# A change to a kernel

A Trainium2 kernel in raw Bass. Each change is traced through the code before it is run; then its result is given, and at the end why.

## The inputs

From the reference program:

~~~python
D_MODEL = 1024
BATCH = 1
SEQ = 512
DEPTH = 2
N_MIXERS = 2
N_GLA_LAYERS = (DEPTH + 1) // 2
N_SWA_LAYERS = DEPTH // 2
GLA_HEADS = 4
GLA_DK = D_MODEL // 2
GLA_DV = D_MODEL
GLA_HK = GLA_DK // GLA_HEADS
GLA_HV = GLA_DV // GLA_HEADS
GLA_GATE_RANK = 16
GLA_GATE_NORMALIZER = 16.0
GLA_CHUNK = 64
GLA_IN = 2 * GLA_DK + 2 * GLA_DV + GLA_GATE_RANK
SWA_HEAD_DIM = 64
SWA_Q_HEADS = D_MODEL // SWA_HEAD_DIM
SWA_GROUP = 8
SWA_KV_HEADS = SWA_Q_HEADS // SWA_GROUP
SWA_WINDOW = 128
SWA_BLOCK = SWA_WINDOW
SWA_IN = (SWA_Q_HEADS + 2 * SWA_KV_HEADS) * SWA_HEAD_DIM
D_FF = 4 * D_MODEL
NORM_EPS = 1e-6
POOL_WINDOWS = (2, 4, 8, 16)
POOL_GROUP = D_MODEL // 8
POOL_WIDTH = POOL_GROUP * len(POOL_WINDOWS)
SSM_D_INNER = D_MODEL
SSM_HEAD_DIM = 64
SSM_HEADS = SSM_D_INNER // SSM_HEAD_DIM
SSM_GROUPS = 2
SSM_STATE = 128
SSM_CONV = 4
SSM_CHUNK = 128
SSM_CONV_DIM = SSM_D_INNER + 2 * SSM_GROUPS * SSM_STATE
EVEN_IN = POOL_WIDTH + SSM_D_INNER + SSM_CONV_DIM + SSM_HEADS
def setup_inputs(seed=0):
    out = dict(first_inputs(seed))
    for name, value in second_inputs(seed + 1).items():
        if name != "x":
            out[name + "_2"] = value
    return out
def setup_inputs(seed=0):
    import zlib
    import numpy as np
    out = dict(_drawn_inputs(seed))
    spreads = {}
    factors = {'gla_b_gate_up': 8.0,
     'swa_sinks': 7.274,
     'pool_scale_2': 3.714,
     'conv_b_2': 8.0,
     'd_skip_2': 8.0,
     'ssm_norm_w_2': 4.522,
     'q_norm_w_2': 8.0,
     'kv_norm_w_2': 5.023,
     'fgate_b_2': 29.944}
    for name, (base, spread) in spreads.items():
        noise = np.random.default_rng([zlib.crc32(name.encode()), seed]).standard_normal(out[name].shape)
        drawn = base * np.exp(spread * noise) if base else spread * noise
        out[name] = __import__('jax').numpy.asarray(drawn.astype(out[name].dtype))
    for name, factor in factors.items():
        out[name] = (out[name] * factor).astype(out[name].dtype)
    return out
~~~

## The kernel

This version passes the check below. Parts that the changes do not touch are left out, as marked.

~~~python
import itertools
from contextlib import ExitStack
from dataclasses import dataclass
import numpy as np
import concourse.bass as bass
from concourse import mybir
F32 = mybir.dt.float32
F32R = mybir.dt.float32r
U32 = mybir.dt.uint32
BF16 = mybir.dt.bfloat16
ALU = mybir.AluOpType
ACT = mybir.ActivationFunctionType
AX = mybir.AxisListType.X
P = 128
# ... lines 15 to 21 left out
TAIL = 6
# ... lines 23 to 26 left out
V_MIXPRE, V_MLPPRE, V_BQ, V_BK, V_BV, V_PSC, V_CW, V_CB, V_SN, V_QN, V_KN = 0, 16, 32, 40, 41, 42, 46, 94, 106, 114, 118
# ... lines 28 to 45 left out
    half = 16
# ... lines 47 to 58 left out
        self.sem, self.n, self.at = sem, 0, {}
    def tick(self, *key, by=1):
        self.n += by
        if key:
            self.at[key] = self.n
        return by
    def name(self, *key):
        self.at[key] = self.n
# ... lines 67 to 69 left out
    def wait_ge(self, sig, *key):
        value = sig.n if not key else sig.at[key] if self.counted else sig.at.get(key, 0)
        if self.passed.get(sig, 0) < value:
            self.passed[sig] = value
            self.e.wait_ge(sig.sem, value)
# ... lines 75 to 80 left out
def program(nc, d, out):
    with ExitStack() as ctx:
# ... lines 83 to 98 left out
        AH = sb("AH", [P, 8, T], F32R)
        al_off = base[0]
        AL = sb("AL", [P, 8, T], F32R)
# ... lines 102 to 110 left out
        Y = sb("Y", [P, NT, D])
        tb_off = base[0]
        TB = sb("TB", [P, 2, D])
# ... lines 114 to 216 left out
        mm = Sig(ctx.enter_context(nc.semaphore("matmul_done")))
        sc = Sig(ctx.enter_context(nc.semaphore("scalar_done")))
        ve = Sig(ctx.enter_context(nc.semaphore("vector_done")))
# ... lines 220 to 229 left out
        BA, BB = [0, 1, 2, 3], [4, 5, 6, 7]
        AHL = [(AH[:, k, :], AL[:, k, :]) for k in range(8)]
# ... lines 232 to 236 left out
        def cols(w, c0, n):
            return lambda kc: [(0, n, w[kc * P:(kc + 1) * P, c0:c0 + n])]
        def row(ap, n):
            return ap.rearrange("(o n) -> o n", o=1).broadcast_to((P, n))
        def vcol(c):
            return VC[:, c:c + 1]
        def stc(k, t):
            return ST[:, 96 + 4 * k + t:97 + 4 * k + t]
        def y_tile(t, kc):
# ... lines 246 to 274 left out
        def weight_hi(e, w, i):
# ... lines 276 to 280 left out
            if i in mixed:
                source, *at = mixed[i]
                w.wait_ge(*at)
                e.activation(WH[:, s, 0:n], source, ACT.Copy).then_inc(hi.sem, hi.tick(i))
                return
            w.wait_ge(landed[s], i)
            e.activation(WH[:, s, 0:n], WS[:, s, 0:n], ACT.Copy).then_inc(hi.sem, hi.tick(i))
# ... lines 288 to 293 left out
                e.tensor_tensor(blocks(WH[:, s, 0:384])[:, :, 32:48], blocks(WS[:, s, 0:384])[:, :, 32:48],
                                blocks(WH[:, s, 0:384].bitcast(F32))[:, :, 32:48], ALU.subtract).then_inc(lo.sem, lo.tick(i))
                return
            source = mixed[i][0] if i in mixed else WS[:, s, 0:n]
            e.tensor_tensor(WL[:, s, 0:n], source, WH[:, s, 0:n].bitcast(F32), ALU.subtract).then_inc(lo.sem, lo.tick(i))
        def weight_steps(put, e, w, name, nk, k0=0):
            for kc in range(k0, nk):
                put(e, w, first[name] + kc + NS)
                yield kc
        def gemm(e, w, name, kind, src, nk, xs, banks, ready, held, mw=P, head=None, tail=0, late=False):
            if name not in first:
                first[name] = len(stream)
                stream.extend(src(kc) for kc in range(nk))
            i0 = first[name]
            def one(kc, m, weight, x, cs=slice(0, T), start=False, stop=False):
                s, n, b = (i0 + kc) % NS, width(i0 + kc), banks[m]
                if kind == "F":
                    return e.matmul(PS[b][0:mw, cs], weight[:, s, m * mw:(m + 1) * mw], x[:, cs], start=start, stop=stop,
                                    skip_group_check=head is not None)
                return e.matmul(PS[b][:, 0:n], x[:, m * P:(m + 1) * P], weight[:, s, 0:n], start=start, stop=stop,
                                skip_group_check=head is not None)
# ... lines 315 to 326 left out
            if head is not None:
                k0 = HEAD
                for half in range(2):
# ... lines 330 to 332 left out
                    ms = range(count(0)) if kind == "F" else (2 * half, 2 * half + 1)
                    for kcs in (range(HEAD - 2), range(HEAD - 2, HEAD)):
                        for kc in kcs:
                            w.wait_ge(hi, i0 + kc)
                            for at in ready(kc, half, False):
                                w.wait_ge(*at)
                            for m in ms:
                                if kc == 0 and held.get(banks[m]):
                                    w.wait_ge(*held[banks[m]])
                                one(kc, m, WH, xs[kc][0], cs, start=kc == 0 and (kind == "T" or half == 0))
                        for kc in kcs:
                            for at in ready(kc, half):
                                w.wait_ge(*at)
                            for m in ms:
                                one(kc, m, WH, xs[kc][1], cs)
                for kc in range(HEAD):
                    w.wait_ge(lo, i0 + kc)
                    for m in range(count(kc)):
                        q = one(kc, m, WL, xs[kc][0])
# ... lines 352 to 354 left out
            for kc in range(k0, k1):
# ... lines 356 to 363 left out
                for k, m in turns:
                    if k == 0 and held.get(banks[m]):
                        w.wait_ge(*held[banks[m]])
                    q = three(k, m)
                    if k == nk - 1:
                        q.then_inc(mm.sem, mm.tick("done", name, m))
# ... lines 370 to 374 left out
            for m in range(count(k1) if tail else 0):
                for kc in range(k1, nk):
# ... lines 377 to 380 left out
                    if kc == 0 and held.get(banks[m]):
                        w.wait_ge(*held[banks[m]])
                    q = three(kc, m)
                    if kc == nk - 1:
                        q.then_inc(mm.sem, mm.tick("done", name, m))
# ... lines 386 to 390 left out
        def narrow(e, w, name, src, b, xs, ready, held):
# ... lines 392 to 400 left out
            for kc in range(8):
                for half in range(2):
                    for at in ready(kc, half):
                        w.wait_ge(*at)
                for x in xs[kc]:
                    q = e.matmul(PS[b][:, :], WH[:, i % NS, 48 * kc:48 * kc + P], x, start=kc == 0 and x is xs[0][0],
                                 stop=kc == 7 and x is xs[7][1])
            q.then_inc(mm.sem, mm.tick("done", name, 0))
            mm.name("used", i)
# ... lines 410 to 420 stand in the diff
                        q = e.transpose(PS[b][:, (2 * c + t) * P:(2 * c + t + 1) * P], src(2 * half + t, 2 * j + c), IDENT)
                q.then_inc(mm.sem, mm.tick("feat", name, half, j))
                held[b] = (ve, "feat", name, half, 2 * j + 1)
        def act_feat(e, w, name, half, banks, gain, free, js=range(4)):
            hs = slice(256 * half, 256 * half + 256)
            for j in js:
                p = PS[banks[j]]
                w.wait_ge(mm, "feat", name, half, j)
                for at in free:
# ... lines 430 to 446 stand in the diff
                    e.tensor_tensor(AL[:, 2 * j:2 * j + 2, hs], p[:, :].rearrange("p (c n) -> p c n", c=2),
                                    AH[:, 2 * j:2 * j + 2, hs].bitcast(F32), ALU.subtract).then_inc(
                                        ve.sem, ve.tick("feat", name, half, 2 * j))
                    ve.name("feat", name, half, 2 * j + 1)
# ... lines 451 to 461 stand in the diff
        def dve_norm_mid(e, w, name, t):
            w.wait_ge(sc, "sq", name, t)
            e.tensor_scalar(stc(6, t), stc(5, t), 1.0 / D, 1e-6, ALU.mult, ALU.add).then_inc(
                ve.sem, ve.tick("ms", name, t))
        def pool_norm_mid(e, w, name, t):
            w.wait_ge(ve, "ms", name, t)
            e.tensor_tensor(stc(7, t), stc(6, t), CK[:, C_PW:C_PW + 1], ALU.pow).then_inc(
                po.sem, po.tick("rstd", name, t))
        def dve_norm_out(e, w, name, t):
            w.wait_ge(po, "rstd", name, t)
            for z in range(2) if t == 3 else [0]:
                c = slice(512 * z, 512 * z + 512) if t == 3 else slice(0, D)
                e.tensor_scalar(Y[:, t, c], X[:, t, c], stc(7, t), None, ALU.mult).then_inc(
                    ve.sem, ve.tick("hn", name, t, z))
            ve.name("hn", name, t, 1)
            ve.name("hn", name, t)
        def pe_rms_close(e, w, name, wsrc, nk, xs, ready, held, evict="sum", head=None, fill=None):
# ... lines 479 to 486 left out
        def act_put(e, w, name, t, cg, b, other):
            if other is None:
                w.wait_ge(mm, "done", f"{name}.{cg}", t)
                w.wait_ge(sc)
                e.activation(JUNK[:, 0:512], PS[b][:, :], ACT.Square, accum_out=stc(cg, t)).then_inc(
                    sc.sem, sc.tick("psq", name, t, cg))
            else:
                w.wait_ge(ve, "sum", name, t, cg)
                w.wait_ge(sc)
                q = TB[:, t // 2, (t % 2) * 512:(t % 2) * 512 + 512]
# ... lines 497 to 508 stand in the diff
            w.wait_ge(*at)
# ... lines 510 to 515 stand in the diff
        def dve_mean0(e, w, name, t):
            w.wait_ge(sc, "psq", name, t, 0)
            e.tensor_scalar(stc(2, t), stc(0, t), 1.0 / D, 1e-6, ALU.mult, ALU.add).then_inc(
                ve.sem, ve.tick("mean0", name, t))
        def dve_mean1(e, w, name, t):
            w.wait_ge(sc, "psq", name, t, 1)
            w.wait_ge(ve, "mean0", name, t)
            e.scalar_tensor_tensor(stc(3, t), stc(1, t), 1.0 / D, stc(2, t), ALU.mult, ALU.add).then_inc(
                ve.sem, ve.tick("mean", name, t))
# ... lines 525 to 528 left out
        def dve_add(e, w, name, t, by_halves=False):
            w.wait_ge(po, "prstd", name, t)
            w.wait_ge(ve, "put", name, t, 1)
            for z in range(2) if by_halves else [0]:
                c = slice(512 * z, 512 * z + 512) if by_halves else slice(0, D)
                e.scalar_tensor_tensor(X[:, t, c], Y[:, t, c], stc(4, t), X[:, t, c], ALU.mult, ALU.add).then_inc(
                    ve.sem, ve.tick("x", name, t, z))
            ve.name("x", name, t, 1)
            ve.name("x", name, t)
        def act_rms_close(e, w, name, nk, other, gain, normed, free, head=None):
# ... lines 539 to 552 left out
            late = weight_steps(weight_hi, e, w, name + ".1", nk, nk - TAIL)
            for _ in range(5):
                next(late)
            if other is None:
                act_put(e, w, name, 3, 1, BA[3], other)
                act_feat(e, w, name, 0, BA, gain, free, [0])
            else:
                run(late)
                act_feat(e, w, name, 0, BA, gain, free, [0])
                act_put(e, w, name, 3, 1, BA[3], other)
# ... lines 563 to 570 stand in the diff
            for t in range(NT):
                dve_put(e, w, name, t, 0, BB[t], other, w_row, wtok)
                dve_mean0(e, w, name, t)
            def fit(t):
                dve_put(e, w, name, t, 1, BA[t], other, w_row, wtok)
                dve_mean1(e, w, name, t)
            fit(0)
            dve_add(e, w, name, 0)
            fit(1)
            if normed:
                dve_norm_mid(e, w, name, 0)
# ... lines 582 to 608 stand in the diff
            pool_rstd(e, w, name, 0)
# ... lines 610 to 618 stand in the diff
                pool_norm_mid(e, w, name, 3)
            w.wait_ge(ve, "hn" if normed else "x", name, 3)
            run(weight_steps(weight_lo, e, w, name + ".1", nk, nk - TAIL))
        def pe_ln_close(e, w, name, wsrc, nk, xs, ready, held, b0, b1, late=False):
            steps = gemm(e, w, name + ".0", "T", wsrc(0), nk, xs, b0, ready, held, late=late)
# ... lines 624 to 631 left out
        def dve_ln_put(e, w, name, t, cg, b, scale):
# ... lines 633 to 636 left out
            e.scalar_tensor_tensor(o, o, scale, PS[b][:, :], ALU.mult, ALU.add).then_inc(
# ... lines 638 to 658 left out
        def dve_ln_last(e, w, name, b0, b1, g, b_, gtok):
            banks = (b0[3], b1[3])
# ... lines 661 to 695 left out
        def dve_ln_close(e, w, name, b0, b1, scale, g, b_, gtok, free, last=False):
# ... lines 697 to 718 left out
        def act_ln_close(e, w, name, nk, b1, free, last=False):
            yield from weight_steps(weight_hi, e, w, name + ".0", nk)
            run(weight_steps(weight_hi, e, w, name + ".1", nk - TAIL))
            late = weight_steps(weight_hi, e, w, name + ".1", nk, nk - TAIL)
# ... lines 723 to 729 left out
            else:
# ... lines 731 to 733 left out
                e.activation(X[:, 2, :], X[:, 2, :], ACT.Copy, scale=ST[:, 78:79]).then_inc(
# ... lines 735 to 832 left out
                    q.then_inc(mm.sem, mm.tick("done", part, m))
# ... lines 834 to 874 left out
        def act_op(e, w, D, q):
# ... lines 876 to 881 left out
            e.activation(D.oh[:, q % 2, :, :], source, ACT.Copy).then_inc(sc.sem, sc.tick("op", D.name, q))
# ... lines 883 to 940 left out
        def dve_summed(e, w, D, q, banks):
            p = PRODUCTS[q % 7]
            pair, (t0, cg) = banks[2:4] if p in ("p7", "p4", "p2") else banks[0:2], PLACE[p]
            for z in range(2):
# ... lines 945 to 952 left out
                else:
                    e.scalar_tensor_tensor(y, y, D.scale, b[:, :], ALU.mult, ALU.add).then_inc(
# ... lines 955 to 968 left out
        def dve_period(e, w, D, c, groups, order, closed, banks, split=None):
            late = None
            for kind, k in walk(8 * len(groups), order):
                if kind == "up" and k == 14 and split is not None:
                    split()
                if late is not None:
                    dve_summed(e, w, D, late, banks)
                    dve_op(e, w, D, late + 2)
                    late = None
                if kind == "product":
                    late = 7 * c + k
# ... lines 980 to 984 left out
        def pool_period(e, w, D, c, groups, order):
            for kind, k in walk(8 * len(groups), order):
# ... lines 987 to 989 left out
                else:
                    weight_lo(e, w, first[f"{D.name}.up{groups[k // 8]}", k % 8] + NS)
        MLP = [Down(f"mlp{j}", d["mlp_w_down"][j], hM, hOH, hOL, 3, "squared", (mm, "feat", ("gla.out", "swa.out")[j], 1, 3),
                    Y, None) for j in range(2)]
        MLP_PERIODS = (((2, 3), WIDE), ((4, 5), WIDE), ((6, 7), EARLY))
        def mlp_banks(c):
            return (BB, BA) if c == 0 else (BA, BB)
        def period_banks(c, o=0):
            return ((BB, BA), (BA, BB))[(c + o) % 2]
        def pe_mlp(e, w, name, layer, ready, held, mid):
            D, up = MLP[layer], d["mlp_w_up"][layer]
            def group(g, b, head=None):
                run(gemm(e, w, f"{name}.up{g}", "F", cols(up, g * 512, 512), 8, AHL, b, ready, held, head=head))
            def closed(g, b):
                for m in range(4):
                    held[b[m]] = (sc, "relu", name, 4 * g + m)
            group(0, BB, mid)
            closed(0, BB)
            group(1, BA)
            closed(1, BA)
            if not raw_at or (D, 0, 0, 0) not in itertools.chain(*raw_at.values()):
                i = first[f"{name}.up1"]
                raw_first(D, [i + j // 2 for j in range(12)] + [i + 6 + j for j in range(4)])
            for c, (groups, order) in enumerate(MLP_PERIODS):
                b, banks = mlp_banks(c)
                for kind, k in walk(8 * len(groups), order):
                    if kind == "product":
                        pe_down(e, w, D, held, c, k, banks)
                        continue
                    g = groups[k // 8]
                    pe_up(e, w, f"{name}.up{g}", cols(up, g * 512, 512), k % 8, b, ready, held)
                    if k % 8 == 7:
                        closed(g, b)
            dn = d["mlp_w_down"][layer][3072:4096, :]
            pe_rms_close(e, w, name, lambda cg: cols(dn, cg * 512, 512), 8, MLP_LAST, hidden(name), held)
        def act_mlp(e, w, name, layer, gain, normed, head):
            D = MLP[layer]
            def closed(g, b):
                for m in range(4):
                    n = 4 * g + m
                    w.wait_ge(mm, "done", f"{name}.up{g}", m)
# ... lines 1031 to 1044 left out
            def split():
                for j in (0, 2):
                    w.wait_ge(sc, "squared", name, 25 + j)
                    w.wait_ge(lo, first[name, 2, "p3"] + 3)
                    e.activation(mHH[0][:, j:j + 2, :], D.half(3, 0)[:, j:j + 2, :], ACT.Copy).then_inc(
# ... lines 1050 to 1105 left out
        def pe_ffn(e, w, name, layer, ready, held, mid):
            D, wg, wu, wd = FFN[layer], d["ffn_w_gate_2"][layer], d["ffn_w_up_2"][layer], d["ffn_w_down_2"][layer]
            def src(g):
# ... lines 1109 to 1112 left out
            def group(g):
                b = ffn_banks(g, layer)
                run(gemm(e, w, f"{name}.up{g}", "F", src(g), 8, AHL, b, ready, held, head=mid if g == 0 else None))
                closed(g, b)
# ... lines 1117 to 1124 left out
            for c, (groups, order) in enumerate(FFN_PERIODS):
                b, banks = period_banks(c, layer)
# ... lines 1127 to 1137 left out
        def act_ffn(e, w, name, layer, head, gains, last):
            D = FFN[layer]
            def closed(g):
                b = ffn_banks(g, layer)
                for m in range(2):
                    n = 2 * g + m
                    w.wait_ge(mm, "done", f"{name}.up{g}", m)
# ... lines 1145 to 1153 left out
                    e.activation(FFN_LAST[j][0], HT[:, k, :], ACT.Copy).then_inc(sc.sem, sc.tick("hid", name, j))
# ... lines 1155 to 1169 left out
        def dve_ffn(e, w, name, layer, head, gtok, last):
            D = FFN[layer]
            def closed(g):
                b = ffn_banks(g, layer)
                for m in range(2):
# ... lines 1175 to 1178 left out
                    w.wait_ge(mm, "done", f"{name}.up{g}", 2 + m)
# ... lines 1180 to 1229 left out
        def pe_gla(e, w, held):
            def first_half():
                w.wait_ge(ld["ident"], 0)
                w.wait_ge(ld["vecs"], 0)
                e.transpose(PS[BB[0]][:, 0:NV], TB[0:NV, 0, 0:P], CK[0:NV, C_ID:C_ID + NV]).then_inc(
                    mm.sem, mm.tick("vecs"))
                held[BB[0]] = (ve, "vecs")
                for t in range(2):
                    w.wait_ge(ve if t else sc, "hn", "n0", t)
                    for j in range(4):
                        for c in range(2):
                            q = e.transpose(PS[BA[j]][:, (2 * c + t) * P:(2 * c + t + 1) * P], y_tile(t, 2 * j + c), IDENT)
                        if t:
                            q.then_inc(mm.sem, mm.tick("feat", "n0", 0, j))
# ... lines 1244 to 1351 left out
                held[gA[t]] = (sc, "gate", t, 1)
            def gated(t):
                return (ve, "gated", t)
            def second_gated():
                pe_feat(e, w, "gla.o", g_tile, gated, 1, gD, held)
# ... lines 1357 to 1363 stand in the diff
            w.wait_ge(po, "rank0")
            e.activation(JUNK[:, 0:16], gRK[:, 0:16].bitcast(F32), ACT.Square).then_inc(sc.sem, sc.tick())
            w.wait_ge(ld["x0"], 0)
            act_sumsq(e, w, "n0", 0)
            w.wait_ge(ld["x1"], 0)
# ... lines 1369 to 1372 left out
            e.activation(Y[:, 0, :], X[:, 0, :], ACT.Copy, scale=stc(7, 0)).then_inc(sc.sem, sc.tick("hn", "n0", 0))
# ... lines 1374 to 1386 left out
            e.activation(MB[:, 0:2 * P], SWAM, ACT.Copy).then_inc(sc.sem, sc.tick())
            w.wait_ge(ld["ident"], 0)
            e.activation(MB[:, 2 * P:3 * P], IDENT, ACT.Copy).then_inc(sc.sem, sc.tick("masks"))
            load(e, "gains0", (GB[:, 0, :], row(d["ln_mix_post"][0], D)), (GB[:, 1, :], row(d["ln_mlp_post"][0], D)))
            w.wait_ge(ld["gate_up"], 0)
            e.activation(gWG[:, :], gE[2], ACT.Copy).then_inc(sc.sem, sc.tick("gate_up"))
# ... lines 1393 to 1395 left out
            e.activation(gRK[0:16, :], PS[gB[0]][0:16, :], ACT.Copy).then_inc(sc.sem, sc.tick("rank"))
            w.wait_ge(sc, "rank")
            e.activation(gRK[64:80, :], gRK[0:16, :].bitcast(F32), ACT.Copy).then_inc(sc.sem, sc.tick("rank_again"))
            for kc in weight_steps(weight_hi, e, w, "gla.k", 8):
# ... lines 1400 to 1403 left out
                elif kc == 5:
                    for t in range(NT):
                        w.wait_ge(sc, "abs", t)
                        e.activation(gLN[:, t, :], gLN[:, t, :], ACT.Exp, scale=-1.0).then_inc(sc.sem, sc.tick("exp", t))
# ... lines 1408 to 1411 left out
            for h in range(4):
                w.wait_ge(mm, "done", "gla.k", h)
                e.activation(gK[:, h, :], PS[gC[h]][:, :], ACT.Copy).then_inc(sc.sem, sc.tick("k", h))
            def decays(h):
# ... lines 1416 to 1418 left out
                e.activation(gE[j[0]], PS[b][:, :], ACT.Exp, scale=1.0 / 16).then_inc(sc.sem, sc.tick("dec", h))
                w.wait_ge(*g_slot_free(h, 1))
                e.activation(gE[j[1]], PS[b][:, :], ACT.Exp, scale=-1.0 / 16).then_inc(sc.sem, sc.tick("inv", h))
                w.wait_ge(ve, "last", h)
                e.activation(gBL[:, 1, h, :], gBL[:, 0, h, :], ACT.Exp, scale=1.0 / 16).then_inc(sc.sem, sc.tick("chunkdec", h))
                w.wait_ge(ve, "tocome", h)
                e.activation(gE[j[2]], gE[j[2]], ACT.Exp, scale=1.0 / 16).then_inc(sc.sem, sc.tick("end", h))
# ... lines 1426 to 1428 left out
            def values(cg, banks):
                for t in range(NT):
                    w.wait_ge(mm, "done", f"gla.v{cg}", t)
                    e.activation(Y[:, t, cg * 512:(cg + 1) * 512], PS[banks[t]][:, :], ACT.Copy).then_inc(
# ... lines 1433 to 1462 left out
            act_rms_close(e, w, "gla.out", 8, None, V_MLPPRE, True, [(mm, "done", "gla.out.1", 3)],
                          head=lambda: act_feat(e, w, "gla.o", 1, gD, None, []))
        def dve_gla(e, w):
# ... lines 1466 to 1476 left out
            e.tensor_copy(VC[:, :], PS[BB[0]][:, 0:NV]).then_inc(ve.sem, ve.tick("vecs"))
# ... lines 1478 to 1516 left out
            for h in range(4):
                b3, j = PS[gB[h]][:, :].rearrange("p (n c) -> p n c", c=64), [g_slot(h, k) for k in range(3)]
                w.wait_ge(sc, "inv", h)
                e.tensor_copy(gBL[:, 0, h, :], b3[:, :, 63]).then_inc(ve.sem, ve.tick("last", h))
                w.wait_ge(ve, "last", h)
# ... lines 1522 to 1569 left out
            def normed(t):
                w.wait_ge(po, "grstd", t)
                for h in range(4):
                    e.scalar_tensor_tensor(Y[:, t, h * 256:(h + 1) * 256],
                                           PS[gOUT[h]][:, (h % 2) * 256:(h % 2) * 256 + 256], ST[:, 84 + h:85 + h],
                                           ROWS[:, R_GN:R_GN + 256], ALU.mult, ALU.mult).then_inc(
                                               ve.sem, ve.tick("normed", t, h))
            def product(t, cg):
                o, y = gG[:, t, cg * 512:(cg + 1) * 512], Y[:, t, cg * 512:(cg + 1) * 512]
                w.wait_ge(sc, "gate", t, cg)
                w.wait_ge(ve, "normed", t, 3)
# ... lines 1581 to 1599 left out
        def pool_gla(e, w):
# ... lines 1601 to 1607 left out
            w.wait_ge(ve, "hn", "n0", 3)
# ... lines 1609 to 1626 left out
            def normed(t):
# ... lines 1628 to 1691 left out
        def pe_attention(e, w, A, held, steps, scores=True, rest=True):
# ... lines 1693 to 1761 left out
        def act_attention(e, w, A, steps, exps=True, rest=True):
            n, name = A.n, A.name
            for u in steps:
                for G in A.ends(u) if rest else ():
                    w.wait_ge(mm, "pv", name, A.last[G.i])
                    for at in A.free:
                        w.wait_ge(*at)
                    e.activation(AH[:, G.c:G.c + 4, G.t * P:(G.t + 1) * P],
                                 PS[A.ob + G.i % 2][:, :].rearrange("p (c n) -> p c n", c=4), ACT.Copy).then_inc(
# ... lines 1771 to 1806 left out
        def dve_attention(e, w, A, steps, maxima=True, division=True, rest=True):
            n, name = A.n, A.name
            for u in steps:
                def largest():
                    if u < n and maxima:
                        G, c, H = A.pairs[u]
                        b = A.sb + 2 * (u % 2)
                        for par in range(2):
                            src = PS[b + par][:, 0:H * G.W].rearrange("p (h w) -> p h w", h=H)
# ... lines 1816 to 1879 left out
        def swa_group(t, kv):
            W = P if t == 0 else 2 * P
# ... lines 1882 to 1892 left out
        def hn(name):
            return lambda t: (ve, "hn", name, t)
        def pe_swa(e, w, held):
            run(gemm(e, w, "swa.q0", "F", cols(sw, 0, 512), 8, AHL, BB, feats("mlp0"), held,
                     head=lambda: pe_feat(e, w, "mlp0", y_tile, hn("mlp0"), 1, BA, held)))
# ... lines 1898 to 1931 left out
        def act_swa(e, w):
# ... lines 1933 to 1966 left out
            late = weight_steps(weight_hi, e, w, "swa.q1", 8, 4)
# ... lines 1968 to 2009 left out
        def pool_swa(e, w):
            for part, nk in (("swa.q0", 8), ("swa.kv", 8), ("swa.q1", 4)):
                run(weight_steps(weight_lo, e, w, part, nk))
            late = weight_steps(weight_lo, e, w, "swa.q1", 8, 4)
# ... lines 2014 to 2031 left out
            e.tensor_tensor(dd, t1, dd, ALU.subtract).then_inc(ve.sem, ve.tick(name, "rest"))
# ... lines 2033 to 2066 left out
        def pe_even(e, w, held):
            run(gemm(e, w, "ev.u", "F", cols(ew, 0, 512), 8, AHL, eA, feats("mlp1"), held,
                     head=lambda: pe_feat(e, w, "mlp1", x_tile, lambda t: (ve, "x", "mlp1", t), 1, BA, held)))
# ... lines 2070 to 2113 left out
            for kc in gemm(e, w, "ev.x0", "F", cols(ew, 1536, 512), 8, AHL, eX0, feats("mlp1"), held,
                           late=True):
# ... lines 2116 to 2130 left out
                q.then_inc(mm.sem, mm.tick("xs", c))
# ... lines 2132 to 2229 left out
        def act_even(e, w):
# ... lines 2231 to 2256 left out
            def taps(c):
# ... lines 2258 to 2262 left out
                e.activation(eCV[:, c % 4, :], PS[conv_bank(c)][:, :], ACT.Identity, bias=vcol(V_CB + c),
                             scale=vcol(V_CW + 36 + c)).then_inc(sc.sem, sc.tick("tap", c))
# ... lines 2265 to 2350 left out
        def dve_even(e, w):
# ... lines 2352 to 2428 left out
                e.tensor_tensor(pair(eXS[:, :, cs]), p4, dt, ALU.mult).then_inc(ve.sem, ve.tick("xs", c))
# ... lines 2430 to 2465 left out
            def gate(t):
                w.wait_ge(ve, "y", 1, t)
                w.wait_ge(sc, "z", t, 1)
                e.tensor_tensor(Y[:, t, T:2 * T], Y[:, t, T:2 * T], ACC[1][:, t, :], ALU.mult).then_inc(
# ... lines 2470 to 2500 left out
            def normed(t):
                w.wait_ge(po, "yrstd", t)
                e.tensor_scalar(Y[:, t, :], Y[:, t, :], stc(4, t), None, ALU.mult).then_inc(ve.sem, ve.tick("yn", t))
# ... lines 2504 to 2517 left out
        def pool_even(e, w):
# ... lines 2519 to 2526 left out
            def decayed(t, g):
                w.wait_ge(ve, "xs", 4 * g + 3)
                w.wait_ge(sc, "e4")
                w.wait_ge(mm, "xs", 7)
# ... lines 2531 to 2545 left out
            def gate(g, t):
# ... lines 2547 to 2549 left out
                e.tensor_tensor(Y[:, t, gs], Y[:, t, gs], ACC[g][:, t, :], ALU.mult).then_inc(po.sem, po.tick("yz", g, t))
# ... lines 2551 to 2569 left out
        F = [oF[:, j, :].rearrange("p (t e) -> p t e", t=NT) for j in range(4)]
# ... lines 2571 to 2597 left out
        def pe_odd(e, w, held):
# ... lines 2599 to 2601 left out
            run(gemm(e, w, "odd.q", "F", cols(ow, 0, 512), 8, AHL, oB1, feats("ffn0"), held,
                     head=lambda: pe_feat(e, w, "ffn0", x_tile, lambda t: (ve, "x", "ffn0", t), 1, BB, held)))
# ... lines 2604 to 2700 left out
        def act_odd(e, w):
# ... lines 2702 to 2707 left out
            for kc in weight_steps(weight_hi, e, w, "odd.c", 8):
                if kc == 5:
                    w.wait_ge(mm, "f")
                    e.activation(oFR[:, :], CK[0:96, 0:T], ACT.Copy, scale=0.0).then_inc(sc.sem, sc.tick("frow0"))
                elif kc == 6:
                    w.wait_ge(mm, "frow")
                    w.wait_ge(sc, "frow0")
                    e.activation(oFR[0:8, :], PS[oB2[1]][0:8, :], ACT.Copy, scale=-1.0).then_inc(sc.sem, sc.tick("frow"))
            for t in range(NT):
                w.wait_ge(ve, "lat", t)
                w.wait_ge(sc)
                e.activation(JUNK[:, 512:768], Y[:, t, 512:768], ACT.Square, accum_out=ST[:, 16 + t:17 + t]).then_inc(
                    sc.sem, sc.tick("latsq"))
            for t in range(NT):
                w.wait_ge(ve, "cq", t)
                w.wait_ge(sc)
                e.activation(JUNK[:, 0:512], Y[:, t, 0:512], ACT.Square, accum_out=ST[:, 8 + t:9 + t]).then_inc(
                    sc.sem, sc.tick("cqsq"))
            run(weight_steps(weight_hi, e, w, "odd.k", 8))
            for m in range(4):
                w.wait_ge(mm, "done", "odd.k", m)
                e.activation(oK[:, m, :], PS[oB2[m]][:, :], ACT.Copy).then_inc(sc.sem, sc.tick("ok", m))
            for kc in weight_steps(weight_hi, e, w, "odd.v", 8):
                if kc in LAT:
                    c, b = LAT[kc]
                    w.wait_ge(mm, "lat", c)
                    e.activation(AH[:, c, :], PS[b][:, :], ACT.Copy, scale=vcol(V_QN + c if c < 4 else V_KN + c - 4)).then_inc(
                        sc.sem, sc.tick("latf", c))
            for t in range(NT):
                w.wait_ge(mm, "done", "odd.v", t)
                e.activation(oV[:, t, :], PS[oB1[t]][:, :], ACT.Copy).then_inc(sc.sem, sc.tick("ov", t))
# ... lines 2739 to 2742 left out
            for m in range(2):
                w.wait_ge(mm, "done", "odd.rope", m)
                e.activation(oQR[:, m, :], PS[oB2[2 + m]][:, :], ACT.Copy, scale=96.0 ** -0.5).then_inc(
# ... lines 2746 to 2748 left out
            for t in range(NT):
                w.wait_ge(mm, "done", "odd.mv", t)
                e.activation(oMV[:, t, :], PS[oBK[t]][:, :], ACT.Copy).then_inc(sc.sem, sc.tick("mv", t))
            def nope(m):
                w.wait_ge(mm, "done", "odd.nope", m)
                for z in range(2):
                    e.activation(oMQ[0:64, 2 * m + z, :], PS[oB2[m]][64 * z:64 * z + 64, :], ACT.Copy,
                                 scale=96.0 ** -0.5).then_inc(sc.sem, sc.tick("nope", m))
# ... lines 2757 to 2769 left out
        def dve_odd(e, w):
# ... lines 2771 to 2774 left out
            for t in range(NT):
                w.wait_ge(mm, "done", "odd.l", t)
                e.tensor_copy(Y[:, t, 512:808], PS[oB2[t]][:, 0:296]).then_inc(ve.sem, ve.tick("lat", t))
# ... lines 2778 to 2793 left out
            for t in range(NT):
                w.wait_ge(mm, "done", "odd.c", t)
                e.tensor_copy(Y[:, t, 0:512], PS[oB1[t]][:, :]).then_inc(ve.sem, ve.tick("cq", t))
# ... lines 2797 to 2802 left out
            for t in range(NT):
                w.wait_ge(po, "latrstd")
                e.tensor_scalar(Y[:, t, 512:768], Y[:, t, 512:768], ST[:, 20 + t:21 + t], None, ALU.mult).then_inc(
                    ve.sem, ve.tick("latn", t))
                w.wait_ge(po, "cqrstd")
                e.tensor_scalar(Y[:, t, 0:512], Y[:, t, 0:512], ST[:, 12 + t:13 + t], None, ALU.mult).then_inc(
# ... lines 2809 to 2834 left out
        def pool_odd(e, w):
            run(weight_steps(weight_lo, e, w, "odd.q", 8))
            run(weight_steps(weight_lo, e, w, "odd.l", 8))
            e.memset(TB[:, 0, 0:384], 0.0).then_inc(po.sem, po.tick("kr0"))
            w.wait_ge(po, "kr0")
            w.wait_ge(ve, "lat", 3)
            e.tensor_copy(TB[:, 0, 0:384].rearrange("p (t n) -> p t n", t=NT)[:, :, 64:96], Y[:, :, 768:800]).then_inc(
# ... lines 2842 to 2855 left out
            for kc in weight_steps(weight_lo, e, w, "odd.mk", 2):
# ... lines 2857 to 2860 left out
                for j in range(4):
                    js = slice(32 * j, 32 * j + 32)
                    e.tensor_tensor(oMQ[64:96, 4 * kc + j, :], oQR[js, kc, :], oQT[js, kc, :], ALU.add).then_inc(
                        po.sem, po.tick("rope", kc))
                    w.wait_ge(po, "rope", kc)
            for part, nk in (("odd.mv", 2), ("odd.nope", 4)):
                run(weight_steps(weight_lo, e, w, part, nk))
            pool_ln_close(e, w, "odd.out", 8)
        def tensor(e, w):
            held = {}
            pe_gla(e, w, held)
            pe_mlp(e, w, "mlp0", 0, feats("gla.out"), held,
                   lambda: pe_feat(e, w, "gla.out", y_tile, hn("gla.out"), 1, BA, held))
            pe_feat(e, w, "mlp0", y_tile, hn("mlp0"), 0, BA, held)
            pe_swa(e, w, held)
            pe_mlp(e, w, "mlp1", 1, feats("swa.out"), held,
                   lambda: pe_feat(e, w, "swa.out", y_tile, hn("swa.out"), 1, BA, held))
            pe_feat(e, w, "mlp1", x_tile, lambda t: (ve, "x", "mlp1", t), 0, BA, held)
            pe_even(e, w, held)
            pe_ffn(e, w, "ffn0", 0, feats("ev.out"), held,
                   lambda: pe_feat(e, w, "ev.out", x_tile, lambda t: (ve, "x", "ev.out", t), 1, BA, held))
            pe_feat(e, w, "ffn0", x_tile, lambda t: (ve, "x", "ffn0", t), 0, BB, held)
# ... lines 2883 to 2946 left out
        for engine in (tensor, scalar, vector, gpsimd, sync):
# ... lines 2948 to 2997 left out
~~~

## The check

Each version is built for the chip and then run in the instruction-level simulator with its race detector on. The run must end, and the outputs must be finite and agree with the reference within bounds. A version can fail by a data race, a semaphore race, a deadlock, NaN or inf, wrong values, a read of memory that it has not written, or a refusal by the build. The simulator fills memory that was never written with NaN and refuses most reads of bytes that still belong to an earlier tile.

## Change 1, to the kernel above

~~~diff
--- before.py
+++ after.py
@@ -410,11 +410,13 @@
         def run(steps):
             for _ in steps:
                 pass
-        def pe_feat(e, w, name, src, toks, half, banks, held):
+        def pe_feat(e, w, name, src, toks, half, banks, held, last=None):
             for j in range(4):
                 b = banks[j]
                 if held.get(b):
                     w.wait_ge(*held[b])
+                if j == 3 and last is not None:
+                    w.wait_ge(*last)
                 for c in range(2):
                     for t in range(2):
                         w.wait_ge(*toks(2 * half + t), j // 2)
@@ -430,17 +432,18 @@
                     w.wait_ge(*at)
                 if gain is None:
                     e.activation(AH[:, 2 * j:2 * j + 2, hs], p[:, :].rearrange("p (c n) -> p c n", c=2),
-                                 ACT.Copy).then_inc(sc.sem, sc.tick("feat", name, half, j))
+                                 ACT.Copy).then_inc(sc.sem, sc.tick("feat", name, half, 2 * j))
+                    sc.name("feat", name, half, 2 * j + 1)
                 else:
                     w.wait_ge(ve, "vecs")
                     for c in range(2):
                         e.activation(AH[:, 2 * j + c, hs], p[:, 256 * c:256 * c + 256], ACT.Copy,
-                                     scale=vcol(gain + 2 * j + c)).then_inc(sc.sem, sc.tick("feat", name, half, j))
+                                     scale=vcol(gain + 2 * j + c)).then_inc(sc.sem, sc.tick("feat", name, half, 2 * j + c))
         def dve_feat(e, w, name, half, banks, gain, free, js=range(4)):
             hs = slice(256 * half, 256 * half + 256)
             for j in js:
                 p = PS[banks[j]]
-                w.wait_ge(sc, "feat", name, half, j)
+                w.wait_ge(sc, "feat", name, half, 2 * j)
                 for at in free:
                     w.wait_ge(*at)
                 if gain is None:
@@ -451,11 +454,12 @@
                 else:
                     for c in range(2):
                         k = 2 * j + c
+                        w.wait_ge(sc, "feat", name, half, k)
                         e.scalar_tensor_tensor(AL[:, k, hs], p[:, 256 * c:256 * c + 256], vcol(gain + k),
                                                AH[:, k, hs].bitcast(F32), ALU.mult, ALU.subtract).then_inc(
                                                    ve.sem, ve.tick("feat", name, half, k))
         def feats(name):
-            return lambda kc, half, rest=True: [(ve, "feat", name, half, kc) if rest else (sc, "feat", name, half, kc // 2)]
+            return lambda kc, half, rest=True: [(ve, "feat", name, half, kc) if rest else (sc, "feat", name, half, kc)]
         def act_sumsq(e, w, name, t):
             w.wait_ge(sc)
             e.activation(JUNK[:, :], X[:, t, :], ACT.Square, accum_out=stc(5, t)).then_inc(sc.sem, sc.tick("sq", name, t))
@@ -497,12 +501,18 @@
                 e.activation(JUNK[:, 0:512], q, ACT.Square, accum_out=stc(cg, t)).then_inc(
                     sc.sem, sc.tick("psq", name, t, cg))
         def dve_put(e, w, name, t, cg, b, other, w_row, wtok):
-            o, wr = Y[:, t, cg * 512:(cg + 1) * 512], w_row[:, cg * 512:(cg + 1) * 512]
             if other is None:
-                w.wait_ge(sc, "psq", name, t, cg)
+                o, wr = Y[:, t, cg * 512:(cg + 1) * 512], w_row[:, cg * 512:(cg + 1) * 512]
+                if (t, cg) == (3, 1):
+                    w.wait_ge(mm, "done", f"{name}.{cg}", t)
+                else:
+                    w.wait_ge(sc, "psq", name, t, cg)
                 w.wait_ge(*wtok)
                 e.tensor_tensor(o, PS[b][:, :], wr, ALU.mult).then_inc(ve.sem, ve.tick("put", name, t, cg))
                 return
+            dve_sum(e, w, name, t, cg, b, other)
+            dve_gain(e, w, name, t, cg, w_row, wtok)
+        def dve_sum(e, w, name, t, cg, b, other):
             q = TB[:, t // 2, (t % 2) * 512:(t % 2) * 512 + 512]
             ap, at = other(t, cg)
             w.wait_ge(mm, "done", f"{name}.{cg}", t)
@@ -510,6 +520,9 @@
             if cg:
                 w.wait_ge(sc, "psq", name, t, 0)
             e.tensor_tensor(q, PS[b][:, :], ap, ALU.add).then_inc(ve.sem, ve.tick("sum", name, t, cg))
+        def dve_gain(e, w, name, t, cg, w_row, wtok):
+            o, wr = Y[:, t, cg * 512:(cg + 1) * 512], w_row[:, cg * 512:(cg + 1) * 512]
+            q = TB[:, t // 2, (t % 2) * 512:(t % 2) * 512 + 512]
             w.wait_ge(ve, "sum", name, t, cg)
             w.wait_ge(*wtok)
             e.tensor_tensor(o, q, wr, ALU.mult).then_inc(ve.sem, ve.tick("put", name, t, cg))
@@ -563,8 +576,9 @@
             act_feat(e, w, name, 0, BA, gain, free, [1])
             sumsq(2)
             run(late)
+            act_feat(e, w, name, 0, BA, gain, free, [2])
             sumsq(3)
-            act_feat(e, w, name, 0, BA, gain, free, [2, 3])
+            act_feat(e, w, name, 0, BA, gain, free, [3])
         def dve_rms_close(e, w, name, other, w_row, wtok, gain, normed, free, head=None):
             if head is not None:
                 head()
@@ -582,27 +596,37 @@
             dve_add(e, w, name, 1)
             if normed:
                 dve_norm_out(e, w, name, 0)
-            fit(2)
-            if normed:
+            if other is None:
                 dve_norm_mid(e, w, name, 1)
                 dve_norm_out(e, w, name, 1)
-            if other is None:
-                fit(3)
+                fit(2)
+                dve_put(e, w, name, 3, 1, BA[3], other, w_row, wtok)
                 dve_add(e, w, name, 2)
+                dve_mean1(e, w, name, 3)
             else:
+                dve_sum(e, w, name, 2, 1, BA[2], other)
+                if normed:
+                    dve_norm_mid(e, w, name, 1)
+                dve_gain(e, w, name, 2, 1, w_row, wtok)
+                dve_mean1(e, w, name, 2)
+                if normed:
+                    dve_norm_out(e, w, name, 1)
                 dve_add(e, w, name, 2)
                 fit(3)
             dve_feat(e, w, name, 0, BA, gain, free, [0])
-            dve_add(e, w, name, 3, not normed)
-            dve_feat(e, w, name, 0, BA, gain, free, [1])
             if normed:
+                dve_add(e, w, name, 3)
+                dve_feat(e, w, name, 0, BA, gain, free, [1])
                 dve_norm_mid(e, w, name, 2)
+                dve_feat(e, w, name, 0, BA, gain, free, [2])
                 dve_norm_mid(e, w, name, 3)
                 dve_norm_out(e, w, name, 2)
-            dve_feat(e, w, name, 0, BA, gain, free, [2])
-            if normed:
                 dve_norm_out(e, w, name, 3)
-            dve_feat(e, w, name, 0, BA, gain, free, [3])
+                dve_feat(e, w, name, 0, BA, gain, free, [3])
+            else:
+                dve_feat(e, w, name, 0, BA, gain, free, [1])
+                dve_add(e, w, name, 3, True)
+                dve_feat(e, w, name, 0, BA, gain, free, [2, 3])
         def pool_rms_close(e, w, name, nk, normed):
             run(weight_steps(weight_lo, e, w, name + ".0", nk))
             run(weight_steps(weight_lo, e, w, name + ".1", nk - TAIL))
@@ -610,9 +634,8 @@
             pool_rstd(e, w, name, 1)
             if normed:
                 pool_norm_mid(e, w, name, 0)
+                pool_norm_mid(e, w, name, 1)
             pool_rstd(e, w, name, 2)
-            if normed:
-                pool_norm_mid(e, w, name, 1)
             pool_rstd(e, w, name, 3)
             if normed:
                 pool_norm_mid(e, w, name, 2)
@@ -1357,7 +1380,7 @@
             pe_feat(e, w, "gla.o", g_tile, gated, 0, gD, held)
             pe_rms_close(e, w, "gla.out", lambda cg: cols(d["gla_w_out"][0], cg * 512, 512), 8, AHL, feats("gla.o"),
                          held, evict="put", head=second_gated)
-            pe_feat(e, w, "gla.out", y_tile, lambda t: (ve, "hn", "gla.out", t), 0, BA, held)
+            pe_feat(e, w, "gla.out", y_tile, lambda t: (ve, "hn", "gla.out", t), 0, BA, held, (sc, "psq", "gla.out", 3, 1))
         def act_gla(e, w):
             load(e, "ident", (CK[:, 0:C_PW + 16], d["k_const"][:, 0:C_PW + 16]))
             load(e, "vecs", (TB[0:NV, 0, 0:P], d["k_vecs"]))
~~~

### Trace

**Step 1. The hunks.**
- H1 `pe_feat`: new argument `last`, a TensorE wait before the transposes of j = 3.
- H2 `act_feat`: the `sc` key "feat" is now per chunk `2*j + c` instead of per bank j.
- H3 `dve_feat`: the outer wait is on `2 * j`, and a new wait on `k` sits inside the gain loop. `feats` waits on `kc` instead of `kc // 2`.
- H4 `dve_put`: for `other is None` and (t, cg) = (3, 1), it waits on `mm` "done" instead of `sc` "psq". The other path is split into `dve_sum` and `dve_gain` (TB, Y).
- H5 `act_rms_close`: feat j = 2 moves ahead of `sumsq(3)`.
- H6 `dve_rms_close`: reordered. The banks are BA = 0..3.
- H7 `pool_rms_close`: `pool_norm_mid(1)` moves ahead of `pool_rstd(2)`.
- H8 `pe_gla`: passes `last = (sc, "psq", "gla.out", 3, 1)`.

**Step 2. H2 and H3, the gain path, before the change.** Both activations ticked the key `("feat", name, half, j)`. `tick` overwrites `self.at[key]`, so the key held the count after c = 1. `dve_feat` therefore started on `PS[banks[j]]` only after both ScalarE reads of that bank had completed.

**Step 3. The same path after the change.** Take "gla.out", gain `V_MLPPRE`, half 0, j = 0, bank BA[0] = 0.
- ScalarE c = 0 reads `p[:, 0:256]`, writes `AH[:, 0, 0:256]`, and ticks key 0 at count n+1.
- ScalarE c = 1 reads `p[:, 256:512]`, writes `AH[:, 1, 0:256]`, and ticks key 1 at n+2.
- VectorE waits on key `2 * j` = 0 (n+1), and on k = 0, the same value. It then issues `scalar_tensor_tensor(AL[:, 0, hs], p[:, 0:256], ...)`.
- VectorE c = 1 waits on key 1 (n+2).

The SBUF side is covered, since each `AH[:, k, hs]` read waits for its own writer. Does anything order VectorE's c = 0 read of bank 0 against ScalarE's c = 1 read of bank 0? The `free` wait is `(mm, "done", "gla.out.1", 3)`, long passed. The ScalarE loop over c has no wait on `ve` between its two activations. Nothing orders them. Both start when count n+1 lands, on all 128 partitions, so on all four quadrants.

The Trainium skill, "PSUM — Partial Sum Buffer", states that two engines on one bank and quadrant at once collide. That includes a ScalarE read against a VectorE read, and disjoint columns of the bank. The same pairing repeats for j = 1, 2, 3 (keys 2/3, 4/5, 6/7 on banks 1, 2, 3) and for half 1. The first call with a gain is probably "n0" (`V_MIXPRE`), whose call lines are left out. "gla.out" at line 1463 is certain. This is an unordered pair on one PSUM bank.

**Step 4. H2 and H3 with `gain is None`.** One activation reads the whole bank, and keys `2*j` and `2*j + 1` name the same count. `dve_feat` waits on `2*j`, which follows the only ScalarE read. `feats` with `rest=False` for kc = 0..7 finds keys 0..7 in both paths, and each key follows the write of `AH[:, kc, hs]`. Bank release is still `(ve, "feat", name, half, 2*j + 1)`, and that VectorE instruction waited on ScalarE key `2*j + 1`. Both points close.

**Step 5. H4 at (3, 1), name "gla.out".** Two instructions read `PS[BA[3]]`, bank 3:
- ScalarE `act_put(e, w, name, 3, 1, BA[3], other)` waits on `(mm, "done", "gla.out.1", 3)` and on its own `sc`, then reads `PS[b][:, :]` with Square.
- VectorE `dve_put(..., 3, 1, BA[3], ...)` now waits on the same `(mm, "done", "gla.out.1", 3)` and on `wtok`, then reads `PS[b][:, :]`.

Before the change `w.wait_ge(sc, "psq", name, t, cg)` put the second read after the first. Is psq (3, 1) implied by an earlier VectorE wait? The preceding `fit(2)` waits on psq (2, 1), a smaller count. `dve_norm_mid(1)` waits on `sq` 1, which ScalarE issues before `act_put(3, 1)`. Its position is in left-out lines. `dve_mean1(3)`, which does wait on psq (3, 1), comes after the put. Both reads cover all 512 columns of bank 3 and are released by one matmul completion. This is a second unordered ScalarE/VectorE pair on one bank.

**Step 6. H1 and H8.** With the put no longer behind psq (3, 1), the release of bank 3 to TensorE no longer implies that ScalarE's read is done. The `last` wait before the j = 3 transposes restores that. ScalarE ticks psq (3, 1) after a wait on `mm` "done", which TensorE issues before `pe_feat`, so no cycle forms. This orders TensorE against ScalarE only. It leaves the pair of step 5 unordered. Whether "swa.out" also passes `other = None` is in left-out lines.

**Step 7. H4, the split.** `dve_sum` followed by `dve_gain` is the old body, with `q`, `o` and `wr` recomputed by the same expressions. In the `else` order, `dve_gain(2, 1)` waits on `(ve, "sum", name, 2, 1)`, and `dve_norm_mid(1)` between them touches only `stc(6, 1)` and `stc(5, 1)`. No fault here.

**Step 8. H6 and H7, deadlock check.** The GpSimd order is now rstd 0, rstd 1, norm_mid 0, norm_mid 1, rstd 2, rstd 3, norm_mid 2, norm_mid 3.
- `other is None`: VectorE issues ms 1, waits on rstd 1 of the norm, then `fit(2)` gives mean 2. GpSimd serves norm_mid 1 before rstd 2, which matches. `dve_add(2)` needs prstd 2, from mean 2, already issued. `dve_add(3)` needs prstd 3, from `dve_mean1(3)`, issued before it.
- `else`: ms 1, then mean 2, then `dve_norm_out(1)`. GpSimd can meet each in its order.
- ScalarE issues psq (2, 1) and `sq` 1 in left-out lines, so their order against the new VectorE order cannot be checked. If `act_put(2, 1)` precedes `sumsq(1)` it needs only "sum" (2, 1) or `mm`, and VectorE issues "sum" (2, 1) before waiting on `sq` 1.

The unconditional `dve_norm_mid(1)` under `other is None` needs `normed`, which is True for "gla.out".

**Step 9. H5 and the tail of H6.** The ScalarE order is feat 1, sq 2, late weights, feat 2, sq 3, feat 3. The VectorE order is add 3, feat 1, ms 2, feat 2, ms 3, hn 2, hn 3, feat 3. Feat 2 needs the j = 2 transposes, which need hn 0 and 1 and bank 2 released by the t = 2 put or sum, all earlier on VectorE. `sumsq(3)` needs x 3, issued first. The waits agree in order. For `not normed`, feat 1 ahead of add 3 needs only x 0, x 1 and bank 1. No cycle appears in the printed lines.

**Step 10. Weighing.** No new operand, shape or allocation appears, so a build refusal is not expected. Values are unaffected if reads return true data, and the semaphores only count up. Two unordered ScalarE/VectorE reads of one PSUM bank are present on every schedule. The first is the c = 0 `scalar_tensor_tensor` against the c = 1 activation in gain calls such as "gla.out" (step 3). The second is the (3, 1) put against the Square on bank 3 (step 5). The remaining doubt is whether the race detector reports read against read, which the Trainium skill does not say. The forecast is a PSUM bank conflict, first met in the earliest `dve_feat` call with a gain.

Verdict before the run: it fails with a data race (chance of passing: 30 in 100).

### Result

The version failed with a data race.

~~~text
PsumBankConflict: PSUM bank conflict (core 0): DVE READ(PS0) and the earlier Activation READ(PS0) both use PSUM bank 0, partitions 0-31, and nothing orders them: the earlier instruction is Activation instruction #10 and engine DVE is only synchronized with Activation instructions through #9.
Prior Instruction I-12729 : ACT Activation out=[dt.float32r@AH_51_set+512:[[4096, 128], [1, 256]]] in=[dt.float32@PS0_set+256:[[512, 128], [1, 256]], 0, dt.float32@VC_49_set+1:[[120, 128], [1, 1]], 0] func=ActivationFunctionType.Copy  update:S[scalar_done]++1
Current Instruction I-16754 : DVE TensorScalarPtr wait:S[scalar_done]>=5 out=[dt.float32r@AL_52_set:[[4096, 128], [1, 256]]] in=[dt.float32@PS0_set:[[512, 128], [1, 256]], dt.float32@VC_49_set:[[120, 128], [1, 1]], dt.float32@AH_51_set:[[4096, 128], [1, 256]]] op0=AluOpType.mult reverse0=False op1=AluOpType.subtract reverse1=False apply_transpose=False is_tensor_scalar_addr=False is_scalar_tensor_tensor=True is_tensor_tensor_scan=False negate_second_output=False  update:S[vector_done]++1
~~~

## Trying a fix

Step 3 found this fault: Activation #10 is the c = 1 `activation` on PS0+256, and DVE waits only for `scalar_done` >= 5, through #9, before its c = 0 read of PS0. Step 5's put on bank 3 has the same slip and is mended too.

~~~diff
--- before.py
+++ after.py
@@ -444,5 +444,5 @@
             for j in js:
                 p = PS[banks[j]]
-                w.wait_ge(sc, "feat", name, half, 2 * j)
+                w.wait_ge(sc, "feat", name, half, 2 * j + 1)
                 for at in free:
                     w.wait_ge(*at)
@@ -504,8 +504,5 @@
             if other is None:
                 o, wr = Y[:, t, cg * 512:(cg + 1) * 512], w_row[:, cg * 512:(cg + 1) * 512]
-                if (t, cg) == (3, 1):
-                    w.wait_ge(mm, "done", f"{name}.{cg}", t)
-                else:
-                    w.wait_ge(sc, "psq", name, t, cg)
+                w.wait_ge(sc, "psq", name, t, cg)
                 w.wait_ge(*wtok)
                 e.tensor_tensor(o, PS[b][:, :], wr, ALU.mult).then_inc(ve.sem, ve.tick("put", name, t, cg))
~~~

Key `2 * j + 1` is the count of the last ScalarE read of the bank in both gain paths, so every VectorE read follows it; `feats` keeps its per-chunk keys for TensorE. The (3, 1) put again follows the Square, whose own waits need nothing that VectorE issues later, so no cycle is expected. The main risks are left-out waits on the old "feat" keys and the reordered `sumsq` and norm steps. Chance of passing: 85 in 100.

The patched version passed the check.

The pass confirms that the reported pair is ordered. It does not prove the bank 3 hunk, which no run tested alone, and the patched version was not run on a chip. The patch cures the fault. It gives up VectorE's early start on chunk c = 0 and the early put at (3, 1), while `feats` keeps its per-chunk keys for TensorE. The inner wait on `k` is now redundant.

## Why change 1 failed

The deciding rule is in the Trainium skill, "PSUM — Partial Sum Buffer": two engines may not access one bank and quadrant at once, even as two reads of disjoint columns. Before the change both activations ticked one key, which `tick` overwrote with the later count, and the put at (3, 1) waited for "psq".

A chip would be harmed when the reads overlap: that page reports `PSUM_COLLISION`, status 1004, and mostly wrong data for colliding readers.

The trace in hindsight. Step 3 decided it, and its pairing holds.

The result settles the doubt in step 10: the detector reports a read against a read. Step 3 guessed "n0" as the first gain call from left-out lines, and the `VC_49_set` columns 0 and 1 fit `V_MIXPRE` = 0. The bank 3 pair of step 5 was never run to a report, and the patched version orders it as well. Steps 5, 6 and 8 rested partly on left-out lines of `act_rms_close` and the "swa.out" call.

To carry over. When a semaphore key is split from one per PSUM bank into one per column chunk, check every access of one engine to a bank and quadrant against every access of another engine there, reads against reads included. Each such pair must be ordered one way or the other, and a wait for the chunk that is consumed does not order the second engine against the first engine's access to the next chunk.
